# A change to a kernel

A Trainium2 kernel in Tile. Each change is traced through the code before it is run; then its result is given, and at the end why.

## The inputs

From the reference program:

~~~python
D_MODEL = 1024
BATCH = 1
SEQ = 256
DEPTH = 1
N_META = 16
GRID_W = 64
Q_BLOCK = 128
HEAD_DIM = 64
ROPE_THETA = 10000.0
EPS = 1e-6
A_HEADS = 8
A_KV_HEADS = 2
A_GROUP = A_HEADS // A_KV_HEADS
A_WIDTH = A_HEADS * HEAD_DIM
A_KV_WIDTH = A_KV_HEADS * HEAD_DIM
B_HEADS = 4
B_VDIM = 2 * HEAD_DIM
B_WIDTH = B_HEADS * B_VDIM
MIX_WIDTH = A_WIDTH + B_WIDTH
IN_WIDTH = A_WIDTH + 2 * A_KV_WIDTH + 3 * B_WIDTH
D_FF = -(-8 * D_MODEL // (3 * 256)) * 256
GMLP_WIDTH = 512
GMLP_GROUPS = 4
GMLP_GROUP_DIM = GMLP_WIDTH // GMLP_GROUPS
CHUNK = 128
ATTN_PATTERNS = ((128, 1), (512, 4), (2048, 16))
N_ATTN_GROUPS = len(ATTN_PATTERNS)
HEADS_PER_GROUP = 4
HEAD_DIM_2 = 128
ATTN_GROUP_WIDTH = HEADS_PER_GROUP * HEAD_DIM_2
ATTN_WIDTH = N_ATTN_GROUPS * ATTN_GROUP_WIDTH
ROPE_DIM = HEAD_DIM_2 // 4
ROPE_THETA_2 = 500000.0
N_BRANCHES = 2
D_FF_2 = 4 * D_MODEL
D_IN = 2 * GMLP_WIDTH + 3 * ATTN_WIDTH + N_BRANCHES * D_MODEL
NORM_EPS = 1e-6
MASK_VALUE = -1e30
def setup_inputs(seed=0):
    out = dict(first_inputs(seed))
    for name, value in second_inputs(seed + 1).items():
        if name != "x":
            out[name + "_2"] = value
    return out
def setup_inputs(seed=0):
    import zlib
    import numpy as np
    out = dict(_drawn_inputs(seed))
    spreads = {}
    factors = {'a_q_norm_g': 6.855,
     'a_k_norm_g': 6.075,
     'b_lambda_k1': 8.0,
     'b_lambda_q2': 8.0,
     'b_gate_2': 8.0,
     'ln_v_bias_2': 6.886,
     'b_spatial_2': 2.885}
    for name, (base, spread) in spreads.items():
        noise = np.random.default_rng([zlib.crc32(name.encode()), seed]).standard_normal(out[name].shape)
        drawn = base * np.exp(spread * noise) if base else spread * noise
        out[name] = __import__('jax').numpy.asarray(drawn.astype(out[name].dtype))
    for name, factor in factors.items():
        out[name] = (out[name] * factor).astype(out[name].dtype)
    return out
~~~

## The kernel

This version passes the check below. Parts that the changes do not touch are left out, as marked.

~~~python
import heapq
import math
from collections import deque
from contextlib import ExitStack
import numpy as np
import concourse.bass as bass
import concourse.tile as tile
from concourse import mybir
F32 = mybir.dt.float32
F32R = mybir.dt.float32r
BF16 = mybir.dt.bfloat16
AF = mybir.ActivationFunctionType
ALU = mybir.AluOpType
AX = mybir.AxisListType
D = 1024
T = 256
NM = 16
L = T + NM
NF1 = 22
NF2 = 32
EPS = 1e-6
class Plan:
    def __init__(self):
        self.tasks = {}
    def add(self, name, cost, preds=(), chunks=(), prio=None):
        self.tasks[name] = (cost, list(preds), list(chunks), len(self.tasks) if prio is None else prio)
    def order(self):
        done, out, clock = {}, [], 0.0
        left = dict(self.tasks)
# ... lines 30 to 43 left out
        return out
    def chunks(self, order):
        return [c for n in order for c in self.tasks[n][2]]
def plan1():
# ... lines 48 to 76 left out
    last = None
# ... lines 78 to 90 left out
        last = f"WO{k}"
# ... lines 92 to 129 left out
HOLD = 4
LEAD = 4
def ffn_chunks(ups, down, n):
    c = [f"{u}A:{j}" for u in ups for j in range(4)]
    for f in range(LEAD, n):
        c += [f"{u}:{f}" for u in ups] + [f"{down}:{f - LEAD}"]
    return c + [f"{down}:{f}" for f in range(n - LEAD, n)]
CHUNKS = (
# ... lines 138 to 143 left out
def _boxes(ap):
    dims = [(int(a), int(b)) for a, b in ap.ap]
    row = dims[0][0]
    p0, f0 = divmod(int(ap.offset), row)
    parts = (p0, p0 + dims[0][1])
    if ap.space == bass.MemoryType.PSUM:
        return ap.tensor.name, parts, ((0, 1 << 20),)
    runs, width = [f0], 1
    free = [d for d in dims[1:] if d[0] != 0 and d[1] > 1]
    for step, n in reversed(free):
        if step <= width and len(runs) == 1:
            width += step * (n - 1)
        elif len(runs) * n <= 16:
            runs = [r + step * j for r in runs for j in range(n)]
        else:
            width += step * (n - 1) + max(runs) - min(runs)
            runs = [min(runs)]
    return ap.tensor.name, parts, tuple((r, r + width) for r in sorted(runs))
def _meet(a, b):
    if a[1][0] >= b[1][1] or b[1][0] >= a[1][1]:
        return False
    return any(x0 < y1 and y0 < x1 for x0, x1 in a[2] for y0, y1 in b[2])
def _within(a, b):
    if a[1][0] < b[1][0] or a[1][1] > b[1][1]:
        return False
    return all(any(y0 <= x0 and x1 <= y1 for y0, y1 in b[2]) for x0, x1 in a[2])
class Op:
    __slots__ = ("eng", "fn", "args", "kw", "cost", "late", "succ", "npred", "due", "at", "i")
class Recorder:
    def __init__(self, tc, nc):
        self.tc, self.nc = tc, nc
        self.ops, self.acc = [], {}
        self.clock = {e: 0.0 for e in ("tensor", "vector", "scalar", "gpsimd", "sync")}
        self.pe = 0.0
        self.slack = 0.0
    def engine(self, name):
        rec, eng = self, getattr(self.nc, name)
        class Proxy:
            def __getattr__(self, m):
                return lambda *a, **k: rec.add(name, m, getattr(eng, m), a, k)
        return Proxy()
    def add(self, eng, m, fn, args, kw):
        aps = [x for x in args if isinstance(x, bass.AP)]
        outs = [kw[n] for n in ("out", "accum_out") if n in kw]
        ins = [v for n, v in kw.items() if isinstance(v, bass.AP) and n not in ("out", "accum_out")]
        if "out" not in kw:
            outs.append(aps[0])
            ins += aps[1:]
        else:
            ins += aps
        o = Op()
        o.eng, o.fn, o.args, o.kw, o.succ, o.npred, o.i = eng, fn, args, kw, [], 0, len(self.ops)
        o.cost, o.late = self.price(eng, m, outs, ins, kw)
        pred = set()
        w = [_boxes(x) for x in outs if x.space != bass.MemoryType.DRAM]
        r = [_boxes(x) for x in ins if x.space != bass.MemoryType.DRAM]
        for box, wr in [(b, False) for b in r] + [(b, True) for b in w]:
            for j, other, ow in self.acc.get(box[0], ()):
                if (wr or ow) and j != o.i and _meet(box, other):
                    pred.add(j)
        for box, wr in [(b, False) for b in r] + [(b, True) for b in w]:
            lst = self.acc.setdefault(box[0], [])
            if wr:
                lst[:] = [x for x in lst if not _within(x[1], box)]
            lst.append((o.i, box, wr))
        for j in pred:
            self.ops[j].succ.append(o.i)
        o.npred = len(pred)
        if eng == "tensor":
            self.pe += o.cost
            o.due = self.pe
        else:
            o.due = 1e18
        self.ops.append(o)
    def price(self, eng, m, outs, ins, kw):
        def size(x):
            n = 1
            for _, c in list(x.ap)[1:]:
                n *= int(c)
            return n
        n = max([size(x) for x in outs[-1:]] + [size(x) for x in ins[:1]])
        psum = any(x.space == bass.MemoryType.PSUM for x in ins)
        if eng == "tensor":
            if m == "transpose":
                return 110.0, 180.0
            n = size(outs[0])
            if outs[0].dtype == F32 and ins[0].dtype == F32R:
                return max(n, 256) / 2.4 + 2.0, 180.0
            return max(4 * n, 128) / 2.4 + 2.0, 180.0
        if eng == "scalar":
            extra = 93.0 if any(isinstance(kw.get(q), bass.AP) for q in ("scale", "bias")) else 0.0
            return 60.0 + n / 1.2 + extra + (93.0 if "accum_out" in kw else 0.0), 100.0
        if eng == "vector":
            fast = m in ("tensor_scalar", "tensor_copy", "memset") and not psum
            extra = 60.0 if m in ("scalar_tensor_tensor",) and n > 64 else 0.0
            return 68.0 + n * (0.52 if fast else 1.042) + extra, 90.0
        if eng == "gpsimd":
            if kw.get("op") == ALU.pow:
                return 300.0 + 165.0 * n, 150.0
            return 200.0 + 1.0 * n, 150.0
        return 1500.0 if n >= 512 else 300.0, 2200.0
    def flush(self):
        ops = self.ops
        for o in reversed(ops):
            for j in o.succ:
                o.due = min(o.due, ops[j].due - ops[j].cost - o.late)
        heap = {e: [] for e in self.clock}
        base = min(self.clock.values())
        ready = [0.0] * len(ops)
        pending = {e: [] for e in self.clock}
        for o in ops:
            if not o.npred:
                heapq.heappush(pending[o.eng], (0.0, o.i))
        clock = {e: t for e, t in self.clock.items()}
        order = []
        left = len(ops)
        while left:
            best = None
            for e in clock:
                if heap[e] or pending[e]:
                    t = clock[e]
                    if not heap[e]:
                        t = max(t, pending[e][0][0])
                    if best is None or t < best[0]:
                        best = (t, e)
            t, e = best
            while pending[e] and pending[e][0][0] <= t + 1e-9:
                _, i = heapq.heappop(pending[e])
                heapq.heappush(heap[e], (ops[i].due, i))
            _, i = heapq.heappop(heap[e])
            o = ops[i]
            o.at = t
            clock[e] = t + o.cost
            order.append(i)
            left -= 1
            for j in o.succ:
                s = ops[j]
                lat = 0.0 if s.eng == e and e != "sync" else o.late
                ready[j] = max(ready[j], clock[e] + lat)
                s.npred -= 1
                if not s.npred:
                    heapq.heappush(pending[s.eng], (ready[j], j))
        for i in order:
            o = ops[i]
            o.fn(*o.args, **o.kw)
        self.order = [(ops[i].eng, ops[i].at, ops[i].cost) for i in order]
        self.clock = clock
        self.pe = max(clock["tensor"], self.pe)
        self.ops, self.acc = [], {}
class Ring:
    def __init__(self, pool, n, shape, dt, name):
        self.t = [pool.tile(shape, dt, name=f"{name}{i}") for i in range(n)]
        self.i = 0
    def __call__(self):
        t = self.t[self.i % len(self.t)]
        self.i += 1
        return t
class Slots:
    def __init__(self, pool, n, shape, dt, name):
        self.free = deque(pool.tile(shape, dt, name=f"{name}{i}") for i in range(n))
    def get(self):
        return self.free.popleft()
    def put(self, *t):
        self.free.extend(t)
class Weights:
    def __init__(self, engines, pool, dram, order, nraw, nsplit):
        self.v, self.s, self.dma = engines
        self.dram, self.order = dram, order
        self.raw = [pool.tile([128, 1024], F32, name=f"wraw{i}") for i in range(nraw)]
        self.free = deque(
            (pool.tile([128, 1024], F32R, name=f"whi{i}"), pool.tile([128, 1024], F32R, name=f"wlo{i}"))
            for i in range(nsplit)
        )
        self.loaded, self.ready = 0, 0
        self.split = {}
    def load(self, n=1):
        for i in range(self.loaded, min(self.loaded + n, len(self.order))):
            self.dma.dma_start(self.raw[i % len(self.raw)], self.dram[i])
            self.loaded += 1
    def fill(self):
        while self.free and self.ready < self.loaded:
            raw = self.raw[self.ready % len(self.raw)]
            hi, lo = self.free.popleft()
            self.s.activation(hi, raw, AF.Copy)
            self.v.tensor_tensor(lo, raw, hi.bitcast(F32), op=ALU.subtract)
            self.split[self.order[self.ready]] = (hi, lo)
            self.ready += 1
            self.load()
    def get(self, name):
        return self.split[name]
    def done(self, name):
        self.free.append(self.split.pop(name))
        self.fill()
class Banks:
    def __init__(self, pool):
        self.free = deque(pool.tile([128, 512], F32, name=f"bank{i}") for i in range(8))
    def get(self):
        return self.free.popleft()
    def put(self, *bs):
        self.free.extend(bs)
def build(tc, a, out):
    nc = tc.nc
    ctx = ExitStack()
    top = ctx.enter_context(tc.tile_pool(name="top", bufs=1))
    psum = ctx.enter_context(tc.tile_pool(name="psum", bufs=1, space=bass.MemoryType.PSUM))
    ctx.enter_context(tc.manual_schedule())
    R = Recorder(tc, nc)
    B = Banks(psum)
    V, S, G, PE, DMA = (R.engine(n) for n in ("vector", "scalar", "gpsimd", "tensor", "sync"))
    def mm(o, l, r, first, last):
        PE.matmul(o, l, r, start=first, stop=last)
    def split3(o, lh, ll, rh, rl, first, last):
        mm(o, lh, rh, first, False)
        mm(o, lh, rl, False, False)
        mm(o, ll, rh, False, last)
    xres = top.tile([128, 2, D], F32, name="xres")
    ident = top.tile([128, 128], F32, name="ident")
    cols = top.tile([128, 34], F32, name="cols")
    ind = top.tile([128, 2], F32, name="ind")
    half = top.tile([128, 8], F32, name="half")
    ones2 = top.tile([128, 2], F32, name="ones2")
    tiny = Ring(top, 48, [128, 8], F32, "tiny")
    hh = top.tile([128, 8, L], F32R, name="hh")
    hl = top.tile([128, 8, L], F32R, name="hl")
    scr = Ring(top, 2, [128, D], F32, "scr")
    gains = Ring(top, 1, [128, D], F32, "gains")
    mixh = top.tile([128, 8, T], F32R, name="mixh")
    mixl = top.tile([128, 8, T], F32R, name="mixl")
    lamv = top.tile([128, 4, 64], F32, name="lamv")
    junk = top.tile([128, D], BF16, name="junk")
    W = Weights((V, S, DMA), top, a["w"], CHUNKS, 4, 6)
    act = {}
    acc = {}
    V.memset(half, -0.5)
    V.memset(ones2, 1.0)
    def rows(name):
        return bass.AP(tensor=a[name].tensor, offset=a[name].offset, ap=[[0, 128], [1, D]])
    def rstd(ms, n, p=128):
        r = tiny()
        G.tensor_tensor(r[:p, :n], ms, half[:p, :n], op=ALU.pow)
        return r
    def load_gain(name, g=None):
        g = gains() if g is None else g
        DMA.dma_start(g, rows(name))
        return g
    small = [b[:, 256 * j : 256 * j + 256] for b in scr.t for j in range(4)]
    nsmall = [0]
    def scratch():
        nsmall[0] += 1
        return small[nsmall[0] % 8]
    def normed(t, gain):
        h = scr()
        ms = tiny()
        for c in range(2):
            cs = slice(512 * c, 512 * c + 512)
            S.activation(h[:, cs], xres[:, t, cs], AF.Square, scale=1.0 / 32.0, accum_out=ms[:, c : c + 1])
        V.scalar_tensor_tensor(ms[:, 2:3], ms[:, 0:1], EPS, ms[:, 1:2], op0=ALU.add, op1=ALU.add)
        r = rstd(ms[:, 2:3], 1)
        for c in range(2):
            cs = slice(512 * c, 512 * c + 512)
            V.scalar_tensor_tensor(h[:, cs], xres[:, t, cs], r[:, 0:1], gain[:, cs], op0=ALU.mult, op1=ALU.mult)
        transposed(h, hh, hl, 128 * t)
    def transposed(h, hi, lo, c0):
        for b in range(2):
            bk = B.get()
            for j in range(4):
                k = 4 * b + j
                PE.transpose(bk[:, j * 128 : j * 128 + 128], h[:, k * 128 : k * 128 + 128], ident)
            src = bk.rearrange("p (j q) -> p j q", j=4)
            o = (slice(None), slice(4 * b, 4 * b + 4), slice(c0, c0 + 128))
            S.activation(hi[o], src, AF.Copy)
            V.tensor_tensor(lo[o], src, hi[o].bitcast(F32), op=ALU.subtract)
            B.put(bk)
    def proj(chunk, hi, lo, n):
        wh, wl = W.get(chunk)
        bk = B.get()
        for k in range(8):
            ks = slice(k * 128, k * 128 + 128)
            mm(bk[:, :n], wh[:, ks], hi[:, k, :n], k == 0, False)
            mm(bk[:, :n], wh[:, ks], lo[:, k, :n], False, False)
        for k in range(8):
            ks = slice(k * 128, k * 128 + 128)
            mm(bk[:, :n], wl[:, ks], hi[:, k, :n], False, k == 7)
        W.done(chunk)
        return bk
    def tok_mm(bk, ah, al, wh, wl, first, last):
        mm(bk, ah, wh, first, False)
        mm(bk, al, wh, False, False)
        mm(bk, ah, wl, False, last)
    def tok_proj(names, t, bk):
        ts_ = slice(128 * t, 128 * t + 128)
        for j, n in enumerate(names):
            wh, wl = W.get(n)
            for kk in range(2):
                k = 2 * j + kk
                cs = slice(512 * kk, 512 * kk + 512)
                tok_mm(bk, hh[:, k, ts_], hl[:, k, ts_], wh[:, cs], wl[:, cs], k == 0, k == 7)
            if t:
                W.done(n)
    def tok_out(name, k, t, first, last, ah, al):
        wh, wl = W.get(name)
        ts_ = slice(128 * t, 128 * t + 128)
        for c in range(2):
            if first:
                acc[t, c] = B.get()
            cs = slice(512 * c, 512 * c + 512)
            tok_mm(acc[t, c], ah[:, ts_], al[:, ts_], wh[:, cs], wl[:, cs], first, last)
    def out_end(name, n, hi, lo, nb, after):
        for t in range(2):
            for k in range(n - HOLD, n):
                tok_out(f"{name}:{k}", k, t, False, k == n - 1, hi[:, k % nb], lo[:, k % nb])
                if t:
                    W.done(f"{name}:{k}")
            after(t)
    def out_step(name, k, hi, lo, nb):
        for t in range(2):
            tok_out(f"{name}:{k}", k, t, k == 0, False, hi[:, k % nb], lo[:, k % nb])
        W.done(f"{name}:{k}")
    def residual(t):
        for c in range(2):
            cs = slice(512 * c, 512 * c + 512)
            V.tensor_tensor(xres[:, t, cs], acc[t, c], xres[:, t, cs], op=ALU.add)
        B.put(acc[t, 0], acc[t, 1])
    def split_act(a_, f):
        S.activation(mixh[:, f % 8], a_, AF.Copy)
        V.tensor_tensor(mixl[:, f % 8], a_, mixh[:, f % 8].bitcast(F32), op=ALU.subtract)
    def lead_out(t, a_):
        bk = B.get()
        for j in range(4):
            PE.transpose(bk[:, 128 * j : 128 * j + 128], a_[:, 128 * j : 128 * j + 128], ident)
        o = (slice(None), slice(0, 4), slice(128 * t, 128 * t + 128))
        src = bk.rearrange("p (j q) -> p j q", j=4)
        S.activation(mixh[o], src, AF.Copy)
        V.tensor_tensor(mixl[o], src, mixh[o].bitcast(F32), op=ALU.subtract)
        B.put(bk)
    ph1 = ExitStack()
    pa = ph1.enter_context(tc.tile_pool(name="pa", bufs=1))
    rope = pa.tile([128, 4, L], F32, name="rope")
    tabq = pa.tile([128, 4, L], F32, name="tabq")
    tab = {}
    for i, c in enumerate(("A", "B")):
        for j, f in enumerate("cs"):
            tab[f + "k" + c] = rope[:, 2 * i + j]
            tab[f + "q" + c] = tabq[:, 2 * i + j]
    g08 = pa.tile([128, 1], F32, name="g08")
    neglam = pa.tile([128, 1], F32, name="neglam")
    msx = pa.tile([128, 4], F32, name="msx")
    emx = pa.tile([128, 6], F32, name="emx")
    rx = pa.tile([128, 4], F32, name="rx")
    PW = T + NM + NM + NM + T
    prob = pa.tile([128, 4 * PW], F32, name="prob")
    xT = prob[:, : 8 * L].rearrange("p (k q) -> p k q", k=8)
    xm = [scr(), scr()]
    S.activation(msx, half[:, :4], AF.Exp)
    G.memset(xm[1], 0.0)
    DMA.dma_start(cols, a["cols"])
    DMA.dma_start(xT[:, :2], a["xT"][:, :2])
    W.load()
    DMA.dma_start(xT[:, 2:5], a["xT"][:, 2:5])
    DMA.dma_start(xT[:, 5:], a["xT"][:, 5:])
    W.load()
    DMA.dma_start(rope, a["rope1"])
    DMA.dma_start(ident, a["ident"])
    DMA.dma_start(ind, a["ind"])
    W.load()
# ... lines 509 to 512 left out
    for j in range(2):
        DMA.dma_start(xm[1][32 * j : 32 * j + NM], a["xtail"][128 - NM :])
    DMA.dma_start(lamv, bass.AP(tensor=a["lam"].tensor, offset=a["lam"].offset, ap=[[0, 128], [64, 4], [1, 64]]))
    gain = load_gain("ffn_norm_g")
    for k in range(8):
        g = cols[:, 26 + k : 27 + k]
        S.activation(hh[:, k], xT[:, k], AF.Copy, scale=g)
        V.scalar_tensor_tensor(hl[:, k], xT[:, k], g, hh[:, k].bitcast(F32), op0=ALU.mult, op1=ALU.subtract)
    W.fill()
    for i in (0, 1, 2, 3):
        c = ("qA", "kA", "qB", "kB")[i]
        u = 0 if c[1] == "A" else 2
        G.tensor_scalar(tab["c" + c], rope[:, u], cols[:, 2 * i : 2 * i + 1], 0.0, op0=ALU.mult, op1=ALU.add)
        G.tensor_scalar(tab["s" + c], rope[:, u + 1], cols[:, 2 * i + 1 : 2 * i + 2], 0.0, op0=ALU.mult, op1=ALU.add)
    for j, src in enumerate((xres[:, 0], xres[:, 1], xm[0], xm[1])):
        S.activation(junk, src, AF.Square, scale=1.0 / 32.0, accum_out=msx[:, j : j + 1])
    V.tensor_scalar(msx, msx, EPS, None, op0=ALU.add)
    V.tensor_scalar(emx.rearrange("p (j i) -> p j i", j=3), msx[:, :3, None].to_broadcast([128, 3, 2]), EPS, None, op0=ALU.mult)
    G.tensor_tensor(rx, msx, half[:, :4], op=ALU.pow)
    V.tensor_scalar(g08, cols[:, 8:9], 1.0 - (0.8 - 0.6 * math.exp(0.0)), None, op0=ALU.mult)
    ls = tiny()
    lj = junk[:, :128].rearrange("p (a b) -> p a b", a=2)
    for j in range(2):
        V.scalar_tensor_tensor(lj[:, j], lamv[:, 2 * j], 1.0, lamv[:, 2 * j + 1], op0=ALU.mult, op1=ALU.mult,
                               accum_out=ls[:, j : j + 1])
    le = tiny()
    S.activation(le[:, 0:2], ls[:, 0:2], AF.Exp)
    lam_init = 0.8 - 0.6 * math.exp(-0.3 * 0)
    V.scalar_tensor_tensor(neglam, le[:, 1:2], -lam_init, le[:, 0:1], op0=ALU.add, op1=ALU.subtract)
    kname = ["A"] + [f"B{h}" for h in range(4)]
    khi = {k: pa.tile([128, NM + L], F32R, name="khi" + k) for k in kname}
    klo = {k: pa.tile([128, NM + L], F32R, name="klo" + k) for k in kname}
    vhi = {k: pa.tile([128, 3, 128], F32R, name="vhi" + k) for k in kname}
    vlo = {k: pa.tile([128, 3, 128], F32R, name="vlo" + k) for k in kname}
    qring = Slots(pa, 4, [128, 2, T], F32R, "q")
    vT = Slots(pa, 2, [128, T + 128], F32, "vT")
    for t in vT.free:
        V.memset(t[:, T:], 0.0)
    PW = T + NM + NM + NM + T
    pring = Slots(pa, 0, [128, PW], F32, "pr")
    for j in range(4):
        pring.put(prob[:, PW * j : PW * j + PW])
        V.memset(prob[:, PW * j + L : PW * j + L + NM], 0.0)
    sqr = Slots(pa, 3, [128, L], F32, "sq")
    ro = Ring(pa, 4, [128, L], F32, "ro")
    rr = Slots(pa, 3, [128, L], F32, "rr")
    pth = Slots(pa, 3, [128, 2, T], F32R, "pth")
    ptl = Slots(pa, 3, [128, 2, T], F32R, "ptl")
    pmh = Slots(pa, 2, [64, T], F32R, "pmh")
    pml = Slots(pa, 2, [64, T], F32R, "pml")
    rq = pa.tile([128, 8, 4], F32, name="rq")
    ron = pa.tile([128, 4, 4], F32, name="ron")
    rwide = Slots(pa, 2, [128, 384], F32, "rw")
    swap = [q ^ 1 for q in range(32)]
    st = {}
    def rotate(bk, n, kind):
        t1, sh, r = ro(), ro(), rr.get()
        V.stream_shuffle(sh[:, :n], bk[:, :n], swap)
        V.tensor_tensor(t1[:, :n], bk[:, :n], tab["c" + kind][:, :n], op=ALU.mult)
        V.tensor_tensor(sh[:, :n], sh[:, :n], tab["s" + kind][:, :n], op=ALU.mult)
        V.tensor_tensor(r[:, :n], t1[:, :n], sh[:, :n], op=ALU.add)
        return r
    def P1(f):
        c, k = f[0], f[1:]
        n = T if c == "q" else L
        bk = proj("in:" + f, hh, hl, n)
        if c == "v":
            t = vT.get()
            S.activation(t[:, :T], bk[:, :T], AF.Copy)
            V.tensor_copy(t[:, T:].rearrange("p (j i) -> p j i", j=4)[:, :, :NM],
                          bk[:, None, T:L].to_broadcast([128, 4, NM]))
            st["vT" + k] = t
        else:
            sq = sqr.get()
            S.activation(sq[:, :n], bk[:, :n], AF.Square)
            st["sq" + f] = sq
            r = rotate(bk, n, c + k[0])
            if c == "q":
                q = qring.get()
                S.activation(q[:, 0], r[:, :n], AF.Copy)
                V.tensor_tensor(q[:, 1], r[:, :n], q[:, 0].bitcast(F32), op=ALU.subtract)
                rr.put(r)
                st["q" + k] = q
            else:
                st["r" + k] = r
        B.put(bk)
    def K1(k):
        sq = st.pop("sqk" + k)
        bk = B.get()
        for j, c0 in enumerate((0, 128, L - 128)):
            mm(bk[:, 2 * j : 2 * j + 2], sq[:, c0 : c0 + 128], ind, True, True)
        sqr.put(sq)
        ms = tiny()
        V.scalar_tensor_tensor(ms[:, :6], bk[:, :6], 1.0 / 64.0, emx, op0=ALU.mult, op1=ALU.add)
        B.put(bk)
        r = rstd(ms[:, :6], 6)
        w = rwide.get()
        V.tensor_copy(w.rearrange("p (j i) -> p j i", j=6), r[:, :6, None].to_broadcast([128, 6, 64]))
        st["rk" + k] = w
    def K2(k):
        r = st.pop("rk" + k)
        bk = B.get()
        for j, c0 in enumerate((0, 128, L - 128)):
            PE.transpose(bk[:, c0 : c0 + 128], r[:, 128 * j : 128 * j + 128], ident)
        rwide.put(r)
        t = st.pop("r" + k)
        V.tensor_tensor(t, t, bk[:, :L], op=ALU.mult)
        B.put(bk)
        S.activation(khi[k][:, NM:], t, AF.Copy)
        V.tensor_tensor(klo[k][:, NM:], t, khi[k][:, NM:].bitcast(F32), op=ALU.subtract)
        if k == "A":
            S.activation(khi[k][:, :NM], t[:, T:], AF.Copy)
            V.tensor_tensor(klo[k][:, :NM], t[:, T:], khi[k][:, :NM].bitcast(F32), op=ALU.subtract)
        rr.put(t)
    def Q1(k):
        sq = st.pop("sqq" + k)
        bk = B.get()
        for j in range(2):
            mm(bk[:, 2 * j : 2 * j + 2], sq[:, j * 128 : j * 128 + 128], ind, True, True)
        sqr.put(sq)
        ms = tiny()
        V.scalar_tensor_tensor(ms[:, :4], emx[:, :4], 64.0, bk[:, :4], op0=ALU.mult, op1=ALU.add)
        B.put(bk)
        i = int(k[1]) + (4 if k[0] == "B" else 0)
        G.tensor_tensor(rq[:, i], ms[:, :4], half[:, :4], op=ALU.pow)
    def V1(k):
        t = st.pop("vT" + k)
        bk = B.get()
        for j in range(3):
            PE.transpose(bk[:, j * 128 : j * 128 + 128], t[:, j * 128 : j * 128 + 128], ident)
        vT.put(t)
        for j in range(3):
            src = bk[:, 128 * j : 128 * j + 128]
            r = rx[:, (0, 1, 3)[j], None]
            S.activation(vhi[k][:, j], src, AF.Copy, scale=r)
            V.scalar_tensor_tensor(vlo[k][:, j], src, r, vhi[k][:, j].bitcast(F32), op0=ALU.mult, op1=ALU.subtract)
        B.put(bk)
    def scores(q, k, half_, qt, mx, ks):
        ps = slice(64 * half_, 64 * half_ + 64)
        qs = slice(128 * qt, 128 * qt + 128)
        bk = B.get()
        o = bk[:, :L]
        mm(o, q[ps, 0, qs], khi[k][ps, ks], True, False)
        mm(o, q[ps, 0, qs], klo[k][ps, ks], False, False)
        mm(o, q[ps, 1, qs], khi[k][ps, ks], False, True)
        V.reduce_max(mx, o, axis=AX.X)
        return bk
    def softmax2(units, rs):
        t = tiny()
        bks = [scores(q, k, h, qt, t[:, j : j + 1], ks) for j, (q, k, h, qt, _, ks) in enumerate(units)]
        V.scalar_tensor_tensor(t[:, 2:4], t[:, 0:2], -1.0, rs, op0=ALU.mult, op1=ALU.mult)
        for j, u in enumerate(units):
            S.activation(u[4], bks[j][:, :L], AF.Exp, bias=t[:, 2 + j : 3 + j], scale=rs[:, j : j + 1],
                         accum_out=t[:, 4 + j : 5 + j])
            B.put(bks[j])
        r = tiny()
        V.reciprocal(r[:, 0:2], t[:, 4:6])
        return r
    def SA(t):
        for qt in range(2):
            pr = pring.get()
            p = [pr[:, :L], pr[:, L + NM :]]
            q, rs = st[f"qA{t}"], rq[:, t, 2 * qt : 2 * qt + 2]
            u = softmax2([(q, "A", 0, qt, p[0], slice(NM, NM + L)), (q, "A", 1, qt, p[1], slice(0, L))], rs)
            for i in range(2):
                S.activation(p[i], p[i], AF.Copy, scale=u[:, i : i + 1])
            st["pA", t, qt] = pr
        qring.put(st.pop(f"qA{t}"))
    def evac(bk, hi, lo, n, p=128):
        S.activation(hi, bk[:p, :n], AF.Copy)
        V.tensor_tensor(lo, bk[:p, :n], hi.bitcast(F32), op=ALU.subtract)
    def TT(pr, bk, i):
        for qt in range(2):
            for kt in range(2):
                c0 = kt * T + qt * 128
                k0 = kt * 128 + i * (L + 2 * NM)
                PE.transpose(bk[:, c0 : c0 + 128], pr[qt][:, k0 : k0 + 128], ident)
    def TM(pr, bm, w):
        for qt in range(2):
            PE.transpose(bm[:w, qt * 128 : qt * 128 + 128], pr[qt][:, T : T + w], ident)
    def flat(t):
        return t.rearrange("p a b -> p (a b)")
    def TA(t):
        pr = [st.pop(("pA", t, qt)) for qt in range(2)]
        for i in range(2):
            bk = B.get()
            TT(pr, bk, i)
            ph, pl = pth.get(), ptl.get()
            evac(bk, flat(ph), flat(pl), 512)
            B.put(bk)
            st["ptA", t, i] = (ph, pl)
        bm = B.get()
        TM(pr, bm, 64)
        pring.put(*pr)
        mh, ml = pmh.get(), pml.get()
        evac(bm, mh, ml, T, 64)
        B.put(bm)
        st["pmA", t] = (mh, ml)
    def pv(o, k, cs, pt, pm, m0):
        ph, pl = pt
        mh, ml = pm
        ms = slice(m0, m0 + NM)
        for kt in range(2):
            split3(o, vhi[k][:, kt, cs], vlo[k][:, kt, cs], ph[:, kt], pl[:, kt], kt == 0, False)
        split3(o, vhi[k][ms, 2, cs], vlo[k][ms, 2, cs], mh[ms], ml[ms], False, True)
        pth.put(ph)
        ptl.put(pl)
    def VA(t):
        pm = st.pop(("pmA", t))
        for i in range(2):
            bk = B.get()
            pv(bk[:64, :T], "A", slice(64 * i, 64 * i + 64), st.pop(("ptA", t, i)), pm, 32 * i)
            o = (slice(64 * i, 64 * i + 64), t)
            S.activation(mixh[o], bk[:64, :T], AF.Copy)
            V.tensor_tensor(mixl[o], bk[:64, :T], mixh[o].bitcast(F32), op=ALU.subtract)
            B.put(bk)
        pmh.put(pm[0])
        pml.put(pm[1])
    def SB(h):
        for qt in range(2):
            pr = [pring.get() for _ in range(2)]
            p, p1_ = pr[0][:, :L], pr[1][:, :L]
            q, rs = st[f"qB{h}"], rq[:, 4 + h, 2 * qt : 2 * qt + 2]
            ks = slice(NM, NM + L)
            u = softmax2([(q, f"B{h}", j, qt, pr[j][:, :L], ks) for j in range(2)], rs)
            V.tensor_scalar(u[:, 2:3], u[:, 1:2], neglam, None, op0=ALU.mult)
            S.activation(p, p, AF.Copy, scale=u[:, 0:1])
            V.scalar_tensor_tensor(p, p1_, u[:, 2:3], p, op0=ALU.mult, op1=ALU.add)
            st["pB", h, qt] = pr[0]
            pring.put(pr[1])
        qring.put(st.pop(f"qB{h}"))
    def TB(h):
        pr = [st.pop(("pB", h, qt)) for qt in range(2)]
        bk, bm = B.get(), B.get()
        TT(pr, bk, 0)
        TM(pr, bm, 32)
        pring.put(*pr)
        ph, pl = pth.get(), ptl.get()
        evac(bk, flat(ph), flat(pl), 512)
        mh, ml = pmh.get(), pml.get()
        evac(bm, mh[:32], ml[:32], T, 32)
        B.put(bk, bm)
        st["ptB", h] = (ph, pl)
        st["pmB", h] = (mh, ml)
    def VB(h):
        bk = B.get()
        pm = st.pop(("pmB", h))
        pv(bk[:, :T], f"B{h}", slice(0, 128), st.pop(("ptB", h)), pm, 0)
        pmh.put(pm[0])
        pml.put(pm[1])
        sq = sqr.get()
        S.activation(sq[:, :T], bk[:, :T], AF.Square)
        st["o", h] = (bk, sq)
    def N1B(h):
        bk, sq = st["o", h]
        b2 = B.get()
        for j in range(2):
            mm(b2[:, 2 * j : 2 * j + 2], sq[:, j * 128 : j * 128 + 128], ones2, True, True)
        sqr.put(sq)
        ms = tiny()
        V.tensor_scalar(ms[:, :4], b2[:, :4], 1.0 / 128.0, EPS, op0=ALU.mult, op1=ALU.add)
        B.put(b2)
        G.tensor_tensor(ron[:, h, 0:3:2], ms[:, 0:3:2], half[:, 0:2], op=ALU.pow)
    def N2B(h):
        bk, _ = st.pop(("o", h))
        r = ron[:, h]
        b2 = B.get()
        for j in range(2):
            PE.transpose(b2[:, j * 128 : j * 128 + 128], r[:, 2 * j : 2 * j + 1].to_broadcast([128, 128]), ident)
        o = ro()[:, :T]
        S.activation(o, bk[:, :T], AF.Copy, scale=g08)
        V.tensor_tensor(o, o, b2[:, :T], op=ALU.mult)
        S.activation(mixh[:, 4 + h], o, AF.Copy)
        V.tensor_tensor(mixl[:, 4 + h], o, mixh[:, 4 + h].bitcast(F32), op=ALU.subtract)
        B.put(bk, b2)
    def WO(k):
        if k < 8 - HOLD:
            out_step("out1", k, mixh, mixl, 8)
        elif k == 7:
            out_end("out1", 8, mixh, mixl, 8, residual)
    table = dict(P=P1, K1=K1, K2=K2, Q1=Q1, V1=V1)
    for n in ORDER1:
        if n[:2] in ("SA", "TA", "VA", "SB", "TB", "VB"):
# ... lines 796 to 838 left out
    p2 = b2.enter_context(tc.tile_pool(name="p2", bufs=1))
    mask = p2.tile([128, 2, 512], F32, name="mask")
    DMA.dma_start(mask, a["mask"])
    rope2 = p2.tile([128, 2, T], F32, name="rope2")
    DMA.dma_start(rope2, a["rope2"])
    hbg = p2.tile([128, 16], F32, name="hbg")
    V.tensor_scalar(hbg, cols[:, 10:26], 0.5, None, op0=ALU.mult)
    gates = p2.tile([128, 16, T], F32, name="gates")
    v0h = p2.tile([128, 2, 512], F32R, name="v0h")
    v0l = p2.tile([128, 2, 512], F32R, name="v0l")
    vf = {g: p2.tile([128, 2, 512], F32, name=f"vf{g}") for g in (1, 2)}
    qkf = p2.tile([128, 12, T], F32, name="qkf")
    qkr = p2.tile([128, 8, T], F32R, name="qkr")
# ... lines 852 to 868 left out
    st = {}
    def GV(t):
        normed(t, gain)
        bk = B.get()
# ... lines 873 to 888 left out
    def GU(j):
        bk = proj(f"in2:u{j}", nh, nl, T)
        S.activation(uT[:, j], bk[:, :T], AF.Gelu_apprx_tanh)
        B.put(bk)
# ... lines 893 to 929 left out
        bk = proj(f"in2:{c}{g}{s}", nh, nl, T)
# ... lines 931 to 936 left out
        st[c, g, s] = t
# ... lines 938 to 980 left out
        ph, pl, pf_ = p2h.get(), p2l.get(), p2f.get()
# ... lines 982 to 986 left out
        ph, pl, pf_ = st.pop(("pt", s))
        es = slice(128 * s, 128 * s + 128)
        bk = B.get()
        for kt in range(2):
# ... lines 991 to 1001 left out
    def GT(d):
        bk = proj(f"in2:g{d}", nh, nl, T)
        S.activation(gates[:, d], bk[:, :T], AF.Tanh, bias=hbg[:, d : d + 1], scale=0.5)
        B.put(bk)
# ... lines 1006 to 1019 left out
        V.tensor_tensor(bs[0], bs[0], bs[1], op=ALU.add)
# ... lines 1021 to 1036 left out
    G.tensor_tensor(gboth, gpost, gain, op=ALU.mult)
    for t in range(2):
        G.tensor_tensor(xg[t], xres[:, t], gain, op=ALU.mult)
    epost = p2.tile([128, 2], F32, name="epost")
    def mean_square(src, ms):
        for c in range(2):
            S.activation(junk[:, 512 * c : 512 * c + 512], src[c], AF.Square, scale=1.0 / 32.0, accum_out=ms[:, c : c + 1])
    def mixed(t):
        ms = tiny()
# ... lines 1046 to 1069 left out
        bk = B.get()
        tok_proj([f"up2A:{j}" for j in range(4)], t, bk)
        V.tensor_scalar(av[t], bk, 0.0, None, op0=ALU.max)
# ... lines 1073 to 1081 left out
        V.tensor_tensor(a_, a_, a_, op=ALU.mult)
# ... lines 1083 to 1085 left out
    def finish(t):
        ms = tiny()
        mean_square([acc[t, 0], acc[t, 1]], ms)
        V.scalar_tensor_tensor(ms[:, 2:3], ms[:, 0:1], epost[:, t : t + 1], ms[:, 1:2], op0=ALU.add, op1=ALU.add)
        r = rstd(ms[:, 2:3], 1)
        y = scr()
        for c in range(2):
            cs = slice(512 * c, 512 * c + 512)
            V.scalar_tensor_tensor(y[:, cs], acc[t, c], r[:, 0:1], gpost[:, cs], op0=ALU.mult, op1=ALU.mult)
            V.tensor_tensor(y[:, cs], y[:, cs], xres[:, t, cs], op=ALU.add)
            DMA.dma_start(out[t, :, cs], y[:, cs])
# ... lines 1097 to 1100 left out
def _positions():
    return np.concatenate([np.arange(0, T, 2), np.arange(1, T, 2)])
# ... lines 1103 to 1137 left out
    return dict(rope1=rope1, rope2=rope2, mask=mask, ind=ind, ident=np.eye(128, dtype=f))
def _pack(i):
# ... lines 1140 to 1143 left out
    def ft(w, c):
        return w[:, c].reshape(-1, 128, 128).transpose(1, 0, 2).reshape(128, -1)
    def cols_in(n):
        c, k = n[0], n[1:]
        if k == "A":
            return np.arange(512 if c == "k" else 640, 640 if c == "k" else 768)
        i_ = int(k[1:])
        if k[0] == "A":
            return np.concatenate([np.arange(64 * i_, 64 * i_ + 64), np.arange(64 * (i_ + 4), 64 * (i_ + 4) + 64)])
        b = 768 + 512 * "qkv".index(c) + 128 * i_
        return np.arange(b, b + 128)
    def chunk(n):
        kind, _, r = n.partition(":")
# ... lines 1157 to 1204 left out
    for j, n in enumerate(("a_q_norm_g", "a_k_norm_g", "b_q_norm_g", "b_k_norm_g")):
        v = g[n][0]
        cols[:, 2 * j] = np.tile(v, 2)
        cols[:, 2 * j + 1] = np.tile(v[sw], 2)
# ... lines 1209 to 1226 left out
def kernel(**inputs):
# ... lines 1228 to 1231 left out
    aps = {
        n: nc.dram_tensor(f"in_{n}_dram", v.shape, mybir.dt.from_np(v.dtype), kind="ExternalInput").ap()
        for n, v in arrays.items()
    }
    out = nc.dram_tensor("out_0_dram", (2, 128, D), F32, kind="ExternalOutput").ap()
# ... lines 1237 to 1244 left out
~~~

## The check

Each version is built for the chip and then run in the instruction-level simulator with its race detector on. The run must end, and the outputs must be finite and agree with the reference within bounds. A version can fail by a data race, a semaphore race, a deadlock, NaN or inf, wrong values, a read of memory that it has not written, or a refusal by the build. The simulator fills memory that was never written with NaN and refuses most reads of bytes that still belong to an earlier tile. Tile gives a tile its slot at its first write; tiles of one tag take their slots in the order in which the code first writes them, while other ready work may be reordered; a deadlock over slots is found when the kernel is built. The race detector takes semaphore waits and drains, with what follows from them, as order. Queue order serves between TensorE's matmuls and transposes, except in the row-tile case below; on another engine it does not order a compute instruction's write after an earlier compute instruction's read, whatever the distance. It also counts as data races, when nothing orders them, two engines on one PSUM bank and 32-partition quadrant, reads included; two matmuls from different row tiles of one tiling mode into one bank and quadrant; and two Pool instructions in which different Q7 cores both read or both write the same 16 partitions, the cores being counted from each operand's start partition. A wait on an engine's compute instruction covers its earlier compute instructions. Most reads of SBUF or PSUM bytes last written under another tensor's name are refused, padding included.

## Change 1, to the kernel above

~~~diff
--- before.py
+++ after.py
@@ -167,15 +167,14 @@
     if a[1][0] < b[1][0] or a[1][1] > b[1][1]:
         return False
     return all(any(y0 <= x0 and x1 <= y1 for y0, y1 in b[2]) for x0, x1 in a[2])
+ROUNDS = 6
 class Op:
-    __slots__ = ("eng", "fn", "args", "kw", "cost", "late", "succ", "npred", "due", "at", "i")
+    __slots__ = ("eng", "fn", "args", "kw", "cost", "late", "succ", "npred", "at", "i")
 class Recorder:
     def __init__(self, tc, nc):
         self.tc, self.nc = tc, nc
         self.ops, self.acc = [], {}
         self.clock = {e: 0.0 for e in ("tensor", "vector", "scalar", "gpsimd", "sync")}
-        self.pe = 0.0
-        self.slack = 0.0
     def engine(self, name):
         rec, eng = self, getattr(self.nc, name)
         class Proxy:
@@ -209,11 +208,6 @@
         for j in pred:
             self.ops[j].succ.append(o.i)
         o.npred = len(pred)
-        if eng == "tensor":
-            self.pe += o.cost
-            o.due = self.pe
-        else:
-            o.due = 1e18
         self.ops.append(o)
     def price(self, eng, m, outs, ins, kw):
         def size(x):
@@ -229,7 +223,7 @@
             n = size(outs[0])
             if outs[0].dtype == F32 and ins[0].dtype == F32R:
                 return max(n, 256) / 2.4 + 2.0, 180.0
-            return max(4 * n, 128) / 2.4 + 2.0, 180.0
+            return 4 * n / 2.4 + 4.0, 180.0
         if eng == "scalar":
             extra = 93.0 if any(isinstance(kw.get(q), bass.AP) for q in ("scale", "bias")) else 0.0
             return 60.0 + n / 1.2 + extra + (93.0 if "accum_out" in kw else 0.0), 100.0
@@ -242,22 +236,26 @@
                 return 300.0 + 165.0 * n, 150.0
             return 200.0 + 1.0 * n, 150.0
         return 1500.0 if n >= 512 else 300.0, 2200.0
-    def flush(self):
+    def schedule(self, target):
         ops = self.ops
+        due = [0.0] * len(ops)
         for o in reversed(ops):
+            d = target[o.i]
             for j in o.succ:
-                o.due = min(o.due, ops[j].due - ops[j].cost - o.late)
+                lat = 0.0 if ops[j].eng == o.eng else o.late
+                d = min(d, due[j] - ops[j].cost - lat)
+            due[o.i] = d
         heap = {e: [] for e in self.clock}
-        base = min(self.clock.values())
+        pending = {e: [] for e in self.clock}
         ready = [0.0] * len(ops)
-        pending = {e: [] for e in self.clock}
+        left = [o.npred for o in ops]
         for o in ops:
             if not o.npred:
                 heapq.heappush(pending[o.eng], (0.0, o.i))
-        clock = {e: t for e, t in self.clock.items()}
+        clock = dict(self.clock)
+        at = [0.0] * len(ops)
         order = []
-        left = len(ops)
-        while left:
+        while len(order) < len(ops):
             best = None
             for e in clock:
                 if heap[e] or pending[e]:
@@ -268,27 +266,38 @@
                         best = (t, e)
             t, e = best
             while pending[e] and pending[e][0][0] <= t + 1e-9:
-                _, i = heapq.heappop(pending[e])
-                heapq.heappush(heap[e], (ops[i].due, i))
-            _, i = heapq.heappop(heap[e])
+                i = heapq.heappop(pending[e])[1]
+                heapq.heappush(heap[e], (due[i], i))
+            i = heapq.heappop(heap[e])[1]
             o = ops[i]
-            o.at = t
+            at[i] = t
             clock[e] = t + o.cost
             order.append(i)
-            left -= 1
             for j in o.succ:
-                s = ops[j]
-                lat = 0.0 if s.eng == e and e != "sync" else o.late
+                lat = 0.0 if ops[j].eng == e and e != "sync" else o.late
                 ready[j] = max(ready[j], clock[e] + lat)
-                s.npred -= 1
-                if not s.npred:
-                    heapq.heappush(pending[s.eng], (ready[j], j))
+                left[j] -= 1
+                if not left[j]:
+                    heapq.heappush(pending[ops[j].eng], (ready[j], j))
+        return order, at, clock
+    def flush(self):
+        ops = self.ops
+        pe, target = self.clock["tensor"], []
+        for o in ops:
+            if o.eng == "tensor":
+                pe += o.cost
+            target.append(pe if o.eng == "tensor" else 1e18)
+        best = None
+        for _ in range(ROUNDS):
+            order, at, clock = self.schedule(target)
+            if best is None or clock["tensor"] < best[2]["tensor"]:
+                best = order, at, clock
+            target = [at[o.i] + o.cost if o.eng == "tensor" else 1e18 for o in ops]
+        order, at, self.clock = best
         for i in order:
             o = ops[i]
+            o.at = at[i]
             o.fn(*o.args, **o.kw)
-        self.order = [(ops[i].eng, ops[i].at, ops[i].cost) for i in order]
-        self.clock = clock
-        self.pe = max(clock["tensor"], self.pe)
         self.ops, self.acc = [], {}
 class Ring:
     def __init__(self, pool, n, shape, dt, name):
@@ -362,14 +371,13 @@
     ind = top.tile([128, 2], F32, name="ind")
     half = top.tile([128, 8], F32, name="half")
     ones2 = top.tile([128, 2], F32, name="ones2")
-    tiny = Ring(top, 48, [128, 8], F32, "tiny")
+    tiny = Ring(top, 32, [128, 8], F32, "tiny")
     hh = top.tile([128, 8, L], F32R, name="hh")
     hl = top.tile([128, 8, L], F32R, name="hl")
     scr = Ring(top, 2, [128, D], F32, "scr")
     gains = Ring(top, 1, [128, D], F32, "gains")
     mixh = top.tile([128, 8, T], F32R, name="mixh")
     mixl = top.tile([128, 8, T], F32R, name="mixl")
-    lamv = top.tile([128, 4, 64], F32, name="lamv")
     junk = top.tile([128, D], BF16, name="junk")
     W = Weights((V, S, DMA), top, a["w"], CHUNKS, 4, 6)
     act = {}
@@ -494,6 +502,8 @@
     prob = pa.tile([128, 4 * PW], F32, name="prob")
     xT = prob[:, : 8 * L].rearrange("p (k q) -> p k q", k=8)
     xm = [scr(), scr()]
+    ro = Ring(pa, 4, [128, L], F32, "ro")
+    lamv = ro.t[3][:, :256].rearrange("p (a b) -> p a b", a=4)
     S.activation(msx, half[:, :4], AF.Exp)
     G.memset(xm[1], 0.0)
     DMA.dma_start(cols, a["cols"])
@@ -542,10 +552,12 @@
     kname = ["A"] + [f"B{h}" for h in range(4)]
     khi = {k: pa.tile([128, NM + L], F32R, name="khi" + k) for k in kname}
     klo = {k: pa.tile([128, NM + L], F32R, name="klo" + k) for k in kname}
-    vhi = {k: pa.tile([128, 3, 128], F32R, name="vhi" + k) for k in kname}
-    vlo = {k: pa.tile([128, 3, 128], F32R, name="vlo" + k) for k in kname}
+    vhi = {k: pa.tile([128, 3, 256 if k == "A" else 128], F32R, name="vhi" + k) for k in kname}
+    vlo = {k: pa.tile([128, 3, 256 if k == "A" else 128], F32R, name="vlo" + k) for k in kname}
+    G.memset(vhi["A"].bitcast(F32)[:, :, 64:192], 0.0)
+    G.memset(vlo["A"].bitcast(F32)[:, :, 64:192], 0.0)
     qring = Slots(pa, 4, [128, 2, T], F32R, "q")
-    vT = Slots(pa, 2, [128, T + 128], F32, "vT")
+    vT = Slots(pa, 2, [128, T + 64], F32, "vT")
     for t in vT.free:
         V.memset(t[:, T:], 0.0)
     PW = T + NM + NM + NM + T
@@ -554,7 +566,6 @@
         pring.put(prob[:, PW * j : PW * j + PW])
         V.memset(prob[:, PW * j + L : PW * j + L + NM], 0.0)
     sqr = Slots(pa, 3, [128, L], F32, "sq")
-    ro = Ring(pa, 4, [128, L], F32, "ro")
     rr = Slots(pa, 3, [128, L], F32, "rr")
     pth = Slots(pa, 3, [128, 2, T], F32R, "pth")
     ptl = Slots(pa, 3, [128, 2, T], F32R, "ptl")
@@ -579,8 +590,8 @@
         if c == "v":
             t = vT.get()
             S.activation(t[:, :T], bk[:, :T], AF.Copy)
-            V.tensor_copy(t[:, T:].rearrange("p (j i) -> p j i", j=4)[:, :, :NM],
-                          bk[:, None, T:L].to_broadcast([128, 4, NM]))
+            V.tensor_copy(t[:, T:].rearrange("p (j i) -> p j i", j=2)[:, :, :NM],
+                          bk[:, None, T:L].to_broadcast([128, 2, NM]))
             st["vT" + k] = t
         else:
             sq = sqr.get()
@@ -639,13 +650,19 @@
         t = st.pop("vT" + k)
         bk = B.get()
         for j in range(3):
-            PE.transpose(bk[:, j * 128 : j * 128 + 128], t[:, j * 128 : j * 128 + 128], ident)
+            n = (128, 128, 64)[j]
+            PE.transpose(bk[:n, j * 128 : j * 128 + 128], t[:, j * 128 : j * 128 + n], ident)
         vT.put(t)
         for j in range(3):
-            src = bk[:, 128 * j : 128 * j + 128]
-            r = rx[:, (0, 1, 3)[j], None]
-            S.activation(vhi[k][:, j], src, AF.Copy, scale=r)
-            V.scalar_tensor_tensor(vlo[k][:, j], src, r, vhi[k][:, j].bitcast(F32), op0=ALU.mult, op1=ALU.subtract)
+            n = (128, 128, 64)[j]
+            src = bk[:n, 128 * j : 128 * j + 128]
+            r = rx[:n, (0, 1, 3)[j], None]
+            hi, lo = vhi[k][:n, j], vlo[k][:n, j]
+            if k == "A":
+                hi, lo = (v.rearrange("p (a b) -> p a b", a=4)[:, 0:4:3] for v in (hi, lo))
+                src = src.rearrange("p (a b) -> p a b", a=2)
+            S.activation(hi, src, AF.Copy, scale=r)
+            V.scalar_tensor_tensor(lo, src, r, hi.bitcast(F32), op0=ALU.mult, op1=ALU.subtract)
         B.put(bk)
     def scores(q, k, half_, qt, mx, ks):
         ps = slice(64 * half_, 64 * half_ + 64)
@@ -708,24 +725,23 @@
         evac(bm, mh, ml, T, 64)
         B.put(bm)
         st["pmA", t] = (mh, ml)
-    def pv(o, k, cs, pt, pm, m0):
+    def pv(o, k, cs, pt, pm, m0, first=True, last=True):
         ph, pl = pt
         mh, ml = pm
         ms = slice(m0, m0 + NM)
         for kt in range(2):
-            split3(o, vhi[k][:, kt, cs], vlo[k][:, kt, cs], ph[:, kt], pl[:, kt], kt == 0, False)
-        split3(o, vhi[k][ms, 2, cs], vlo[k][ms, 2, cs], mh[ms], ml[ms], False, True)
+            split3(o, vhi[k][:, kt, cs], vlo[k][:, kt, cs], ph[:, kt], pl[:, kt], first and kt == 0, False)
+        split3(o, vhi[k][ms, 2, cs], vlo[k][ms, 2, cs], mh[ms], ml[ms], False, last)
         pth.put(ph)
         ptl.put(pl)
     def VA(t):
         pm = st.pop(("pmA", t))
+        bk = B.get()
         for i in range(2):
-            bk = B.get()
-            pv(bk[:64, :T], "A", slice(64 * i, 64 * i + 64), st.pop(("ptA", t, i)), pm, 32 * i)
-            o = (slice(64 * i, 64 * i + 64), t)
-            S.activation(mixh[o], bk[:64, :T], AF.Copy)
-            V.tensor_tensor(mixl[o], bk[:64, :T], mixh[o].bitcast(F32), op=ALU.subtract)
-            B.put(bk)
+            pv(bk[:, :T], "A", slice(128 * i, 128 * i + 128), st.pop(("ptA", t, i)), pm, 32 * i, i == 0, i == 1)
+        S.activation(mixh[:, t], bk[:, :T], AF.Copy)
+        V.tensor_tensor(mixl[:, t], bk[:, :T], mixh[:, t].bitcast(F32), op=ALU.subtract)
+        B.put(bk)
         pmh.put(pm[0])
         pml.put(pm[1])
     def SB(h):
~~~

### Trace

1. The hunks, in order.
- Recorder: `ROUNDS = 6`, `due`/`pe`/`slack` removed, fp32 matmul price changed, `flush` split into `schedule` and `flush`. Touches emission order only.
- `tiny` ring 48 to 32 tiles.
- `lamv` leaves `top` and becomes a view `ro.t[3][:, :256]`; `ro` is created earlier.
- `vhi["A"]`, `vlo["A"]` become [128, 3, 256], with Pool memsets on columns 64:192.
- `vT` becomes [128, T+64]; the `P1` copy uses `j=2`.
- `V1`: third transpose is 64 wide; for "A" the outputs go to strided column blocks.
- `pv` gains `first`, `last`; `VA` uses one PSUM bank and one accumulation group for both heads, 128 partitions.

2. Scheduler. Does `schedule` still respect the recorded edges? `left = [o.npred for o in ops]` is a fresh copy per round, and an op enters `pending` only when `left[j]` reaches 0, so every round yields a topological order. `at` is a new list per call and `clock = dict(self.clock)` is a copy, so `best` is not overwritten by later rounds. For PSUM `_boxes` returns the whole free range, so matmuls into one bank on overlapping partitions keep their recorded order, including `start=True` first. The edges themselves are computed in the untouched `add`.

3. `tiny` at 32. Is a tile held across 32 later `tiny()` calls in code order? `normed`, `K1`, `Q1`, `N1B`, `softmax2`, `SA`, `SB`, `finish` consume their tiles inside the same task; long-lived values sit in `rq`, `ron`, `rx`, `neglam`. `ls` and `le` end at the `neglam` line. The body of `mixed` is partly left out; its printed line takes one tile. Reuse is a write after read on the same tensor name, which `add` records as an edge. Nothing printed holds a tile that long.

4. `lamv` in `ro3`. Writer: `DMA.dma_start(lamv, ...)`, 4 × 64 = 256 floats of a 272-float row. Readers: the two `scalar_tensor_tensor` lines into `ls`. `rotate` takes two tiles per call: the first call gets `ro0`, `ro1`, the second `ro2` and `sh = ro3`. `stream_shuffle(sh[:, :n], ...)` writes `ro3` after those reads in code order; same tensor name, boxes meet, edge recorded. Later reads of `sh[:, :n]` follow the shuffle that writes all n columns, so columns 256:272 are written before use.

5. `vT`. `V.memset(t[:, T:], 0.0)` covers 64 columns. `rearrange(j=2)` gives blocks of 32; the copy writes 0:16 and 32:48. After `PE.transpose(bk[:64, 256:384], t[:, 256:320], ident)` meta tokens lie on partitions 0..15 and 32..47, zeros elsewhere. `rx[:64, 3]` comes from `xm[1]`, loaded at `32 * j : 32 * j + NM` for j = 0, 1: the same rows. Input has 128 partitions and `ident` is 128 wide; the output is [64, 128]. `src = bk[:64, 256:384]` reads only what was written.

6. `vhi["A"]` layout. `rearrange(a=4)[:, 0:4:3]` selects blocks 0 and 3: columns 0:64 get KV head 0, columns 192:256 get KV head 1. The memsets zero 64:192 for all three slabs on all partitions. With `cs = 0:128` the stationary operand is [V0 | 0]; with `cs = 128:256` it is [0 | V1]. Reads: slabs 0, 1 on 128 partitions, slab 2 on `ms` = 0:16 or 32:48, inside the 64 written. Every read byte has a writer under that tensor. The two memsets start at partition 0 on SBUF, so each Q7 core keeps its own 16 partitions, and they write different tensors. The `scalar_tensor_tensor` has one PSUM input and SBUF operands starting at partition 0; shapes [n, 2, 64] agree on all sides. The memset writes a float32 view of an F32R tile holding zero; the Trainium skill does not say whether a build objects to that, so this stays a residual risk, not a finding.

7. `VA` values. Group start: `first and kt == 0` is true only for i = 0, kt = 0. It covers `bk[:, :T]`, 128 partitions, clearing all four quadrants and setting bits on columns 0:256. Eighteen matmuls follow in one chain. i = 0 adds head 0 into partitions 0:64 and zeros into 64:128; i = 1 does the reverse. `mixh[:, t]` receives the same layout as the two half writes before. The probabilities are finite, so zero weights add zero. The arithmetic matches.

8. `VA` row tiles, one bank. Sequence for t = 0:
- i = 0: six matmuls with K = 128, then three with `ms = 0:16`, operands starting at partition 0.
- i = 1: six with K = 128, then three with `ms = 32:48` (`m0 = 32 * i`), operands `vhi[k][32:48, 2, cs]` and `mh[32:48]` starting at partition 32.
The Trainium skill, "TensorE: Matmul & The Clock Gate", states that the row position of a tile follows the operands' start partition. So the K = 16 matmuls are row tile 0 and row tile 1 of the same small-row mode, each 128 columns wide. All write `bk[:, :T]`: same bank, quadrants 0 to 3. Before the change `bk = B.get()` stood inside the loop, so each bank held one small row tile only: row 0 in the first bank, row 32 in the second. That separation is what the hunk removes.

9. Is there an ordering between the two sets? Between them lie only TensorE instructions on `bk`; the `S.activation` and `V.tensor_tensor` that read the bank now come after both. Tile gives two TensorE instructions queue order alone, which does not serve across row tiles, and the check excludes that case too. The Trainium skill, "PSUM — Partial Sum Buffer", states that different row tiles may not access one bank at once and that software must synchronise them. Could a chain through another engine supply order? The i = 1 meta matmuls read `mh`, `ml`, `vhi`, `vlo`, all written before the i = 0 meta matmuls read them, and they write only `bk`. The i = 1 full matmuls read `ptA, t, 1`, evacuated in `TA(t)` before `VA(t)` in code order, so that wait covers TensorE work that normally precedes `VA`. The six full-array matmuls between the sets carry queue order only; no semaphore wait on the row-0 matmuls is required by any printed line. An accidental wait from interleaved tasks is possible, but it would be needed in all four calls t = 0..3; the task order is left out.

10. Other `pv` caller. `VB` passes `m0 = 0` with defaults `first=True, last=True`: one small row tile per bank, unchanged.

11. Space. Added: `vhi`/`vlo` A, 2 × 3 × 128 × 4 = 3072 B. Removed: `lamv` 1024 B, `vT` 2 × 256 = 512 B, `tiny` 16 × 32 = 512 B. Net about +1 KiB in phase 1; the total cannot be formed from the printed lines.

12. Weighing. Steps 2 to 7 close on data and values. The remaining fault is step 8 and 9: matmuls from row tiles 0 and 32 of one tiling mode accumulate into one bank and the same quadrants with queue order only, met at the first `VA`. A build refusal over space or the memset view is possible but unsupported. The intervening full-array matmuls might be counted as order, which leaves room for a pass. The forecast is a PSUM data race between row tiles in `VA`.

Verdict before the run: it fails with a data race (chance of passing: 30 in 100).

### Result

The version failed with a data race.

~~~text
PsumBankConflict: PSUM bank conflict (core 0): PE WRITE(bank4_67) and the earlier PE WRITE(bank4_67) both use PSUM bank 4, partitions 0-31, and nothing orders them: the earlier instruction is PE instruction #258 and engine PE is only synchronized with PE instructions through #212. PSUM collision: two Tensor Engine matmuls from different row tiles (stationary operands at SBUF partitions 0 and 32, tiling mode 32x128) write the same PSUM bank quadrant (partitions 0-127 and 0-127) without ordering. The PE array runs different row tiles of one tiling mode concurrently; on trn2 this is NRT error 1004 (PSUM_COLLISION) at 4 or more fp32 columns per matmul and silently wrong sums at 1-2 columns.
Prior Instruction I-633 :  PE Matmult out=[dt.float32@bank4_67_set:[[512, 128], [1, 256]]] in=[dt.float32r@pmh0_186_set:[[256, 16], [1, 256]], dt.float32r@vloA_163_set+512:[[768, 16], [1, 128]]] start_tensor_calc=False stop_tensor_calc=False tile_size=(32, 128) tile_position=(0, 0) 
Current Instruction I-642 :  PE Matmult out=[dt.float32@bank4_67_set:[[512, 128], [1, 256]]] in=[dt.float32r@pmh0_186_set+8192:[[256, 16], [1, 256]], dt.float32r@vhiA_158_set+25216:[[768, 16], [1, 128]]] start_tensor_calc=False stop_tensor_calc=False tile_size=(32, 128) tile_position=(32, 0) 
~~~

## Trying a fix

Steps 8 and 9 found this: I-633 (`vloA`, row 0) and I-642 (`vhiA`, row 32) share bank 4 in mode 32x128; PE waits reach only #212, not #258. Both heads need one row tile; block-masked `V1` slabs supply it while keeping the shared bank.

~~~diff
--- before.py
+++ after.py
@@ -664,4 +664,8 @@
             S.activation(hi, src, AF.Copy, scale=r)
             V.scalar_tensor_tensor(lo, src, r, hi.bitcast(F32), op0=ALU.mult, op1=ALU.subtract)
+        if k == "A":
+            for v in (vhi[k], vlo[k]):
+                V.memset(v.bitcast(F32)[32:64, 2, 0:64], 0.0)
+                V.memset(v.bitcast(F32)[0:32, 2, 192:256], 0.0)
         B.put(bk)
     def scores(q, k, half_, qt, mx, ks):
@@ -726,8 +730,8 @@
         B.put(bm)
         st["pmA", t] = (mh, ml)
-    def pv(o, k, cs, pt, pm, m0, first=True, last=True):
+    def pv(o, k, cs, pt, pm, rows, first=True, last=True):
         ph, pl = pt
         mh, ml = pm
-        ms = slice(m0, m0 + NM)
+        ms = slice(0, rows)
         for kt in range(2):
             split3(o, vhi[k][:, kt, cs], vlo[k][:, kt, cs], ph[:, kt], pl[:, kt], first and kt == 0, False)
@@ -739,5 +743,5 @@
         bk = B.get()
         for i in range(2):
-            pv(bk[:, :T], "A", slice(128 * i, 128 * i + 128), st.pop(("ptA", t, i)), pm, 32 * i, i == 0, i == 1)
+            pv(bk[:, :T], "A", slice(128 * i, 128 * i + 128), st.pop(("ptA", t, i)), pm, 64, i == 0, i == 1)
         S.activation(mixh[:, t], bk[:, :T], AF.Copy)
         V.tensor_tensor(mixl[:, t], bk[:, :T], mixh[:, t].bitcast(F32), op=ALU.subtract)
@@ -774,5 +778,5 @@
         bk = B.get()
         pm = st.pop(("pmB", h))
-        pv(bk[:, :T], f"B{h}", slice(0, 128), st.pop(("ptB", h)), pm, 0)
+        pv(bk[:, :T], f"B{h}", slice(0, 128), st.pop(("ptB", h)), pm, NM)
         pmh.put(pm[0])
         pml.put(pm[1])
~~~

Both meta sets in `VA` now take 64 rows from partition 0, one row tile. The masks remove the other head; `vT` leaves zeros at rows 16:32 and 48:64, and all 64 probability rows are written and finite. Space is unchanged. Four small Vector memsets follow the copies through recorded edges. A second fault hidden behind the first, elsewhere in change 1, remains the main risk. Chance of passing: 86 in 100.

The patched version passed the check.

The run confirms that both meta sets from partition 0 leave no row-tile conflict and pass on values; the patched version was not run on a chip. It cures the fault, adding no order beyond the recorded edges of the four memsets, and keeps the shared bank and chain. "Both heads need one row tile" is too strong: a semaphore wait or separate banks would also serve. `VB` needs no mending.

## Why change 1 failed

The rule is the one that step 9 cites: different row tiles of one tiling mode may not write one bank and quadrant at once, and software must order them. Before the change each head had its own bank, read out by Scalar and Vector before `B.put(bk)`. Whether the six full-array matmuls between the two sets prevent the overlap on a chip was not run.

The trace in hindsight. Steps 8 and 9 decided it. Step 7 miscounts: "Eighteen matmuls follow" the start; the chain has 2 × 9 = 18 in all, so seventeen follow. Step 2 calls `add` untouched; the diff removes its `due` and `pe` lines, though the code there that records the edges is unchanged.

Settled doubts: the checker does not take the six full-array matmuls as order, and no accidental wait covered the earlier meta matmul that the message names, I-633. The build accepted both the space and the float32 memset view, which the patched version keeps and uses again in `V1`. Step 3 rested partly on the left-out `mixed`. Step 12's "met at the first `VA`" rested on the left-out task order; it is likely, but the message names no t.

To carry over. When a change merges accumulations from separate PSUM banks into one, list the start partition of each small-K matmul's operands. Different row positions of one tiling mode writing the same quadrant of one bank need a wait or an explicit drain between them. Otherwise keep the banks separate, or let the operands all start at one partition, with zeros in one operand in the rows that belong to the other group.
